# A change to a kernel

A Trainium2 kernel in Tile. Each change is traced through the code before it is run; then its result is given, and at the end why.

## The inputs

From the reference program:

~~~python
D_MODEL = 1024
BATCH = 1
SEQ = 2048
DEPTH = 1
CHUNK = 64
EPS = 1e-6
GDN_HEADS = 4
GDN_DK = 128
GDN_DV = 128
GDN_CONV = 4
GDN_QK = GDN_HEADS * GDN_DK
GDN_W = GDN_HEADS * GDN_DV
MLSTM_HEADS = 4
MLSTM_DH = 64
MLSTM_CONV = 4
MLSTM_W = MLSTM_HEADS * MLSTM_DH
S5_GROUPS = 16
S5_GROUP_CH = 16
S5_STATE = 64
S5_W = S5_GROUPS * S5_GROUP_CH
D_MIX = GDN_W + MLSTM_W + S5_W
D_FF = 2816
FFN_CONV = 3
IN_SPLITS = (GDN_QK, GDN_QK, GDN_W, GDN_W, GDN_HEADS, GDN_HEADS,
             MLSTM_W, MLSTM_W, MLSTM_W, MLSTM_W, MLSTM_HEADS, MLSTM_HEADS,
             S5_W)
D_IN = sum(IN_SPLITS)
kernel_name = 'hybrid_gdn_mlstm_s5_parallel_heads'
_first_inputs = setup_inputs
_narrow_inputs = setup_inputs
~~~

The reference program's inputs, by name, type and shape:

~~~text
x: float32 [1, 2048, 1024]
norm1_w: float32 [1, 1024]
w_in: float32 [1, 1024, 3344]
gdn_conv_w: float32 [1, 4, 1536]
gdn_a_log: float32 [1, 4]
gdn_dt_bias: float32 [1, 4]
gdn_norm_w: float32 [1, 128]
mlstm_conv_w: float32 [1, 4, 512]
mlstm_i_bias: float32 [1, 4]
mlstm_f_bias: float32 [1, 4]
mlstm_norm_w: float32 [1, 64]
s5_lam_re: float32 [1, 16, 64]
s5_lam_im: float32 [1, 16, 64]
s5_log_step: float32 [1, 16, 64]
s5_b_re: float32 [1, 16, 64, 16]
s5_b_im: float32 [1, 16, 64, 16]
s5_c_re: float32 [1, 16, 16, 64]
s5_c_im: float32 [1, 16, 16, 64]
s5_d: float32 [1, 256]
s5_w_glu: float32 [1, 256, 256]
w_out: float32 [1, 1024, 1024]
norm2_w: float32 [1, 1024]
w_up: float32 [1, 1024, 5632]
ffn_conv_w: float32 [1, 3, 5632]
ffn_conv_b: float32 [1, 5632]
w_down: float32 [1, 2816, 1024]
final_norm_w: float32 [1024]
~~~

## The kernel

This version passes the check below. Parts that the changes do not touch are left out, as marked.

~~~python
from contextlib import ExitStack
import concourse.bass as bass
import concourse.tile as tile
from concourse import mybir
from concourse._compat import with_exitstack
F32 = mybir.dt.float32
F32R = mybir.dt.float32r
I32 = mybir.dt.int32
AF = mybir.ActivationFunctionType
ALU = mybir.AluOpType
AX = mybir.AxisListType
SB = bass.MemoryType.SB
PSUM = bass.MemoryType.PSUM
DRAM = bass.MemoryType.DRAM
P = 128
L = 2048
DM = 1024
KD = DM // P
BT = 512
NB = L // BT
NCB = BT // P
H = 4
DFF = 2816
MF = DFF // P
HALF = 1024
EPS = 1e-6
CAP = -1000.0
MAGIC = 12582912.0
NM = 6
LEAD = 4.0
ORDER = ("0123abcdm", "01a2bmc3d", "01ab2m3cd", "01am23bcd")
Q_BUFS, Z_BUFS = 4, 4
C_ID, C_TRI, C_CAPT, C_CAPD, C_MASK, C_UP = 0, 1, 2, 3, 4, 5
C_N = C_UP + 3
def f32(ap):
    return ap.bitcast(F32)
class Clock:
    SEM = 0.26
    DRAIN = {"T": 0.0, "V": 0.12, "A": 0.2, "G": 0.1, "S": 0.0}
    TABLES = {AF.Exp: 1, AF.Silu: 2, AF.Sigmoid: 3, AF.Gelu: 4}
    def __init__(self):
        self.free = {e: 0.0 for e in ("T", "V", "A", "G", "S", "dge", "dma")}
        self.wr, self.rd, self.table, self.slots = {}, {}, None, {}
        self.cold = 0.0
    def size(self, ap):
        n = 1
        for d in ap.shape[1:]:
            n *= d
        return n
# ... lines 50 to 66 left out
    ALL = ((0, 1 << 40),)
    def span(self, ap):
        if ap.space != SB:
            return ap.tensor.name, self.ALL
        dims = sorted((s, n) for s, n in ap.ap[1:] if n > 1 and s)
        size = 1
        while dims and (dims[0][0] <= size or len(dims) > 1 or dims[0][1] > 4):
            s, n = dims.pop(0)
            size += (n - 1) * s
        lo = ap.offset % ap.ap[0][0]
        s, n = dims[0] if dims else (0, 1)
        return ap.tensor.name, tuple((lo + i * s, lo + i * s + size) for i in range(n))
    def after(self, log, span, own, other):
        name, rs = span
        t = 0.0
        for k, (end, by) in log.get(name, {}).items():
            if any(a < hi and lo < b for a, b in k for lo, hi in rs):
                t = max(t, end + own.get(by, other))
        return t
    def note(self, e, op, args, kw):
# ... lines 87 to 114 left out
        for name, rs in outs:
# ... lines 116 to 119 left out
            self.wr[name][rs] = (end, e)
    def last(self, name):
        return max([0.0] + [v[0] for log in (self.wr, self.rd) for v in log.get(name, {}).values()])
    def tile(self, key, bufs, t):
        q = self.slots.setdefault(key, [])
        if len(q) >= bufs:
            self.rd[t.tensor.name] = {self.ALL: (self.last(q[-bufs]), None)}
        q.append(t.tensor.name)
    def slot(self, tag, bufs):
        q = self.slots.get(tag, [])
        return self.last(q[-bufs]) + self.SEM if len(q) >= bufs else 0.0
    def written(self, ap):
        return self.after(self.wr, self.span(ap), {"T": 0.0}, self.SEM)
class Engine:
    def __init__(self, clock, key, eng):
        self.clock, self.key, self.eng = clock, key, eng
    def __getattr__(self, op):
        f = getattr(self.eng, op)
        def call(*args, **kw):
            self.clock.note(self.key, op, args, kw)
            return f(*args, **kw)
        return call
class Pool:
    def __init__(self, clock, pool, name):
        self.clock, self.pool, self.name = clock, pool, name
    def tile(self, shape, dtype, **kw):
        t = self.pool.tile(shape, dtype, **kw)
        if "tag" in kw:
            self.clock.tile(kw["tag"], kw.get("bufs", 1), t)
        return t
class Side:
    def __init__(self, gen):
        self.gen, self.needs = gen, ()
class Hybrid:
    def __init__(self, ctx, tc, ins, cst, out, dbg=None):
        self.ctx, self.tc, self.nc = ctx, tc, tc.nc
        self.ins, self.cst_d, self.out = ins, cst, out
        self.dbg = dbg or {}
        self.clock = Clock()
        self.V, self.A, self.G, self.T, self.S = (
            Engine(self.clock, k, e) for k, e in zip("VAGTS", (tc.nc.vector, tc.nc.scalar, tc.nc.gpsimd,
                                                               tc.nc.tensor, tc.nc.sync)))
    def pool(self, name, side=None, space=None, ctx=None):
        kw = {}
        if side is not None:
            kw["side"] = side
        if space is not None:
            kw["space"] = space
        else:
            kw["reuse_waits"] = "tile"
        p = (ctx or self.ctx).enter_context(self.tc.tile_pool(name=name, bufs=1, **kw))
        return Pool(self.clock, p, "ps" if space == PSUM else name)
    def rsqrt(self, y, x, t):
        V = self.V
        V.tensor_scalar(out=y.bitcast(I32), in0=x.bitcast(I32), scalar1=1, scalar2=None,
                        op0=ALU.logical_shift_right)
        V.tensor_scalar(out=y.bitcast(I32), in0=y.bitcast(I32), scalar1=-1, scalar2=0x5F3759DF,
                        op0=ALU.mult, op1=ALU.add)
        for _ in range(3):
            V.tensor_tensor(out=t, in0=y, in1=y, op=ALU.mult)
            V.scalar_tensor_tensor(out=t, in0=t, scalar=-0.5, in1=x, op0=ALU.mult, op1=ALU.mult)
            V.scalar_tensor_tensor(out=y, in0=t, scalar=1.5, in1=y, op0=ALU.add, op1=ALU.mult)
    def exp(self, y, x, n, r, q, i):
        V = self.V
        V.tensor_scalar(out=y, in0=x, scalar1=-88.0, scalar2=88.0, op0=ALU.max, op1=ALU.min)
        V.tensor_scalar(out=n, in0=y, scalar1=1.4426950408889634, scalar2=MAGIC, op0=ALU.mult, op1=ALU.add)
        V.tensor_scalar(out=n, in0=n, scalar1=MAGIC, scalar2=None, op0=ALU.subtract)
        V.scalar_tensor_tensor(out=r, in0=n, scalar=-0.693359375, in1=y, op0=ALU.mult, op1=ALU.add)
        V.scalar_tensor_tensor(out=r, in0=n, scalar=2.12194440e-4, in1=r, op0=ALU.mult, op1=ALU.add)
        V.tensor_scalar(out=q, in0=r, scalar1=1.0 / 5040, scalar2=None, op0=ALU.mult)
        for c in (1.0 / 720, 1.0 / 120, 1.0 / 24, 1.0 / 6, 0.5, 1.0):
            V.scalar_tensor_tensor(out=q, in0=q, scalar=c, in1=r, op0=ALU.add, op1=ALU.mult)
        V.tensor_scalar(out=i, in0=n, scalar1=127.0, scalar2=8388608.0, op0=ALU.add, op1=ALU.mult)
        V.scalar_tensor_tensor(out=y, in0=q, scalar=1.0, in1=i.bitcast(F32), op0=ALU.add, op1=ALU.mult)
    def setup(self):
        nc, ins, V, A, S = self.nc, self.ins, self.V, self.A, self.S
        cp = self.const = self.pool("const")
        self.dram = self.pool("dram", space=DRAM)
        self.pctx = ExitStack()
        self.ps = self.pool("ps", space=PSUM, ctx=self.pctx)
        self.ident = cp.tile([P, P], F32, name="ident")
        S.dma_start(out=self.ident, in_=self.cst_d[C_ID])
    def params(self):
        nc, ins, V, A, S, cp = self.nc, self.ins, self.V, self.A, self.S, self.const
        rows = cp.tile([P, P], F32, name="rows", tag="rows", bufs=1)
# ... lines 205 to 213 left out
        for _ in range(2):
            self.w_load()
        cst = self.tp.tile([P, C_N - 1, P], F32, name="cst")
# ... lines 217 to 220 left out
        par = self.par = cp.tile([P, P], F32, name="par")
        tp = self.ps.tile([P, 512], F32, tag="sd", bufs=3, name="tp")
        self.T.transpose(out=tp[:, 0:P], in_=rows, identity=self.ident)
        A.activation(out=par, in_=tp[:, 0:P], func=AF.Copy)
        self.n1w = [par[:, k:k + 1] for k in range(8)]
        self.n2w = [par[:, 8 + k:9 + k] for k in range(8)]
        self.gcw = [[par[:, 16 + t * 12 + i:17 + t * 12 + i] for t in range(4)] for i in range(12)]
# ... lines 228 to 231 left out
        self.gb = cp.tile([P, 16], F32, name="gb")
        self.sg = cp.tile([P, 16], F32, name="sg")
        self.na = cp.tile([P, 4], F32, name="na")
# ... lines 235 to 240 left out
        self.al = cp.tile([P, 4], F32, name="al")
        S.dma_start(out=self.al, in_=ins["gdn_a_log"].to_broadcast([P, 4]))
        self.y_d = self.dram.tile([DM, L], F32, name="y_d")
        self.u_d = self.dram.tile([256, 8, 256], F32, name="u_d")
        self.ys_d = self.dram.tile([256, 8, 256], F32, name="ys_d")
        self.x2_d = self.dram.tile([L, DM], F32, name="x2_d")
        self.h2_d = self.dram.tile([KD, P, HALF], F32, name="h2_d")
        self.inj_d, self.toep_d, self.ca_d = [self.dram.tile([P, 16, P], F32, name=nm)
                                              for nm in ("inj_d", "toep_d", "ca_d")]
        self.r8, self.c8, self.s8 = [cp.tile([P, 16], F32, name=nm) for nm in ("r8", "c8", "s8")]
        self.rot_d = self.dram.tile([P, 16, 64], F32, name="rot_d")
        self.s5c = cp.tile([P, 16], F32, name="s5c")
        V.memset(self.s5c, 0.0)
        self.ss2 = cp.tile([P, L // P, 2], F32, name="ss2")
        self.fpar = cp.tile([P, 4, 44], F32, name="fpar")
        self.gr_d = [self.dram.tile([16, P], F32, name=f"gr{b}") for b in range(NB)]
        self.cr_d = [self.dram.tile([16, P], F32, name=f"cr{b}") for b in range(NB)]
    def ffn_params(self):
        T, A, S, ins = self.T, self.A, self.S, self.ins
        yield 30.0
        for j in range(4):
            r = self.const.tile([P, P], F32, tag="rows", bufs=1, name="rows")
            src = ins["ffn_conv_w"][0, j] if j < 3 else ins["ffn_conv_b"][0]
            self.V.memset(r, 0.0)
            S.dma_start(out=r[0:44, :], in_=src.rearrange("(i p) -> i p", p=P))
            yield r, "sd"
            ps = self.ps.tile([P, 512], F32, tag="sd", bufs=3, name="psr")
            T.transpose(out=ps[:, 0:P], in_=r, identity=self.ident)
            A.activation(out=self.fpar[:, j, :], in_=ps[:, 0:44], func=AF.Copy)
    def split(self, hi, lo, w):
        self.A.activation(out=hi, in_=w, func=AF.Copy)
        self.G.tensor_tensor(out=lo, in0=w, in1=f32(hi), op=ALU.subtract)
    def mm(self, out, part, start, stop):
        lh, ll, rh, rl = part
        self.T.matmul(out=out, lhsT=lh, rhs=rh, start=start, stop=False)
        self.T.matmul(out=out, lhsT=lh, rhs=rl, start=False, stop=False)
        self.T.matmul(out=out, lhsT=ll, rhs=rh, start=False, stop=stop)
    def mm3(self, out, parts):
        for k, part in enumerate(parts):
            self.mm(out, part, k == 0, k == len(parts) - 1)
            yield ()
    def phase_a_pools(self):
        rt = "right"
        self.rctx, self.lctx = ExitStack(), ExitStack()
        self.hp = self.pool("hp", side=rt, ctx=self.rctx)
        self.wp = self.pool("wp", side=rt, ctx=self.rctx)
        self.cv = self.pool("cv", side=rt, ctx=self.rctx)
# ... lines 288 to 292 left out
        w_in = self.w_in = self.ins["w_in"][0]
        self.w_order = [c for b in range(NB) for _, _, c in self.ops_a(b)]
        self.w_raw, self.w_rdy = [], []
        self.w_next = 0
        self.ones = self.tp.tile([P, P], F32, name="ones")
        self.V.memset(self.ones, 1.0)
        self.halo, self.hcon, self.htmp = [self.cv.tile([P, 16, 3], F32, name=nm) for nm in ("halo", "hcon", "htmp")]
        self.htap = self.cv.tile([P, 3, 16], F32, name="htap")
        self.Sst = [self.gp.tile([P, P], F32, tag=f"S{h}", bufs=2, name="S") for h in range(H)]
        for t in self.Sst:
            self.V.memset(t, 0.0)
    def x_pool(self):
        self.xctx = ExitStack()
        self.xp = self.pool("xp", side="right", ctx=self.xctx)
    def mlstm_pool(self):
        self.mp = self.pool("mp", ctx=self.lctx)
        self.Cst = self.mp.tile([P, 2, 65], F32, name="Cst")
        self.V.memset(self.Cst, 0.0)
        self.mst = self.mp.tile([P, 4], F32, name="mst", tag="mst", bufs=2)
        self.V.memset(self.mst, 0.0)
        self.ve = self.mp.tile([P, H, 65], F32, name="ve")
        self.V.memset(self.ve[:, :, 64:65], 1.0)
        self.qz = self.mp.tile([P, 2, 2, BT], F32, name="qz")
        self.G.memset(self.qz, 0.0)
    def w_load(self):
        if self.w_next >= len(self.w_order):
            return
        c = self.w_order[self.w_next]
        self.w_next += 1
        t = self.wp.tile([P, KD, P], F32, tag="wr", bufs=2, name="wr")
        if c is None:
            self.G.memset(t, 0.0)
            for j, c0 in enumerate((2048, 3080)):
                self.S.dma_start(out=t[:, :, 8 * j:8 * j + 8],
                                 in_=self.w_in[:, c0:c0 + 8].rearrange("(k p) c -> p k c", p=P))
        else:
            self.S.dma_start(out=t, in_=self.w_in[:, c:c + P].rearrange("(k p) c -> p k c", p=P))
        self.w_raw.append(t)
    def w_split(self):
        while self.w_raw:
            yield self.w_raw[0], lambda: len(self.w_rdy) < 2, "wh", "wl"
            w = self.w_raw.pop(0)
            hi = self.wp.tile([P, KD, P], F32R, tag="wh", bufs=3, name="wh")
            lo = self.wp.tile([P, KD, P], F32R, tag="wl", bufs=3, name="wl")
            self.split(hi, lo, w)
            self.w_rdy.append((hi, lo))
            self.w_load()
    def x_load(self, i):
        xt = self.xp.tile([P, DM], F32, tag="x", bufs=4, name="xt")
        self.S.dma_start(out=xt, in_=self.ins["x"][0, i * P:(i + 1) * P, :])
        self.xq.append(xt)
    def square_sums(self, xt, ss, junk):
        for j in range(2):
            self.A.activation(out=junk, in_=xt[:, j * 512:(j + 1) * 512], func=AF.Square, accum_out=ss[:, j:j + 1])
    def inv_rms(self, out, ss, t):
        V = self.V
        V.tensor_tensor(out=t, in0=ss[:, :, 0], in1=ss[:, :, 1], op=ALU.add)
        V.tensor_scalar(out=t, in0=t, scalar1=1.0 / DM, scalar2=EPS, op0=ALU.mult, op1=ALU.add)
        self.rsqrt(out, t, ss[:, :, 0])
    def x_first(self):
        ss = self.xp.tile([P, NCB, 2], F32, tag="ss", bufs=2, name="ss")
        rs = self.xp.tile([P, 2, NCB], F32, tag="rs", bufs=2, name="rs")
        for t in range(NCB):
            junk = self.xp.tile([P, 512], F32, tag="junk", bufs=1, name="junk")
            self.square_sums(self.xq[t], ss[:, t, :], junk)
            if t % 2:
                self.inv_rms(rs[:, 0, t - 1:t + 1], ss[:, t - 1:t + 1, :], rs[:, 1, t - 1:t + 1])
        for t, x in enumerate(self.xq):
            r = rs[:, 0, t:t + 1]
            if t < 2:
                self.A.activation(out=x, in_=x, func=AF.Copy, scale=r)
            else:
                self.V.tensor_scalar(out=x, in0=x, scalar1=r, scalar2=None, op0=ALU.mult)
        self.xdone = 0
    def x_prep(self, b):
        for tt in range(NCB):
            self.x_load(b * NCB + tt)
            yield 5.0 if b > 1 else 0.0
        ss = self.xp.tile([P, NCB, 2], F32, tag="ss", bufs=2, name="ss")
        rs = self.xp.tile([P, 2, NCB], F32, tag="rs", bufs=2, name="rs")
        for tt in range(NCB):
            junk = self.xp.tile([P, 512], F32, tag="junk", bufs=1, name="junk")
            self.square_sums(self.xq[tt], ss[:, tt, :], junk)
            yield self.xq[tt], 1.0
        self.inv_rms(rs[:, 0, :], ss, rs[:, 1, :])
        for tt in range(NCB):
            yield rs, 0.5
            xt = self.xq[tt]
            self.A.activation(out=xt, in_=xt, func=AF.Copy, scale=rs[:, 0, tt:tt + 1])
        self.xdone = b
    def to_channels(self, xs, k, wcol, hi, lo, psum):
        ps = self.ps.tile([P, 4, P], F32, tag=psum[0], bufs=psum[1], name="psx")
        for j, x in enumerate(xs):
            self.T.transpose(out=ps[:, j, :], in_=x[:, k * P:(k + 1) * P], identity=self.ident)
        flat = ps.rearrange("p a b -> p (a b)")
        self.A.activation(out=hi, in_=flat, func=AF.Copy, scale=wcol)
        self.V.scalar_tensor_tensor(out=lo, in0=flat, scalar=wcol, in1=f32(hi), op0=ALU.mult, op1=ALU.subtract)
    def norm1(self, b, n, ps, w):
        hi = [self.hp.tile([P, BT], F32R, tag=f"hh{k}", name="hh") for k in range(KD)]
        lo = [self.hp.tile([P, BT], F32R, tag=f"hl{k}", name="hl") for k in range(KD)]
        self.hT = (hi, lo)
        prod = self.proj(ps, *w)
        for k in range(KD):
            tag = f"b{(n + 1 + k % 2) % 3}" if b else "sd"
            yield tag, lambda: self.drained >= min(n - 1 + k, n)
            self.to_channels(self.xq, k, self.n1w[k], hi[k], lo[k], (tag, self.bufs[tag]))
            if k > 1:
                yield lo[k - 2]
                next(prod)
        self.xq = []
        if 0 < b < NB - 1:
            self.add_side(self.x_prep(b + 1))
        elif b == 0:
            self.add_side(self.s5_first())
            self.add_side(self.ffn_params())
        yield from prod
    def proj(self, ps, wh, wl):
        hi, lo = self.hT
        yield from self.mm3(ps, [(wh[:, k, :], wl[:, k, :], hi[k], lo[k]) for k in range(KD)])
    def post(self, steps):
        i = self.posts
        self.posts += 1
        yield lambda: self.posted >= i - 1
        yield from steps
        self.posted += 1
    def halo_sums(self):
        V = self.V
        if self.hblock == 1:
            for t in range(3):
                V.tensor_copy(out=self.htap[:, t, 0:12], in_=self.par[:, 16 + t * 12:28 + t * 12])
                V.tensor_copy(out=self.htap[:, t, 12:16], in_=self.par[:, 64 + t * 4:68 + t * 4])
        tap = lambda t, n: self.htap[:, t, :].unsqueeze(2).to_broadcast([P, 16, n])
        V.tensor_tensor(out=self.hcon, in0=self.halo, in1=tap(0, 3), op=ALU.mult)
        for t, n in ((1, 2), (2, 1)):
            V.tensor_tensor(out=self.htmp[:, :, 0:n], in0=self.halo[:, :, t:3], in1=tap(t, n), op=ALU.mult)
            V.tensor_tensor(out=self.hcon[:, :, 0:n], in0=self.hcon[:, :, 0:n], in1=self.htmp[:, :, 0:n], op=ALU.add)
    def conv4(self, b, ps, ci, taps, out):
        V, A = self.V, self.A
# ... lines 431 to 434 left out
        acc = self.cv.tile([P, BT], F32, tag="acc", bufs=3, name="acc")
        A.activation(out=acc, in_=ps, func=AF.Copy, scale=taps[3])
        if b + 1 < NB:
            A.activation(out=self.halo[:, ci, :], in_=ps[:, BT - 3:BT], func=AF.Copy)
        yield acc
        for d in (1, 2, 3):
            V.scalar_tensor_tensor(out=acc[:, d:BT], in0=ps[:, 0:BT - d], scalar=taps[3 - d], in1=acc[:, d:BT],
                                   op0=ALU.mult, op1=ALU.add)
        if b:
            V.tensor_tensor(out=acc[:, 0:3], in0=acc[:, 0:3], in1=self.hcon[:, ci, :], op=ALU.add)
        self.drained += 1
        yield acc
        for o, sl in out:
            A.activation(out=o, in_=acc[sl, :], func=AF.Silu)
    def follow(self, b, kind, i, ps, st):
        A = self.A
        yield ps
        if kind in "qkv":
            t = self.tp.tile([P, BT], F32, tag="g" + kind, bufs=Q_BUFS if kind == "q" else 4, name="g" + kind)
            ci = 4 * "qkv".index(kind) + i
            yield from self.conv4(b, ps, ci, self.gcw[ci], [(t, slice(0, P))])
            st["tiles"][i].append(t)
            return
        if kind == "mq":
            yield from self.conv4(b, ps, 12 + i, self.mcw[i], [(self.qz[0:64, i, 0, :], slice(0, 64)),
                                                            (self.qz[64:128, i, 1, :], slice(64, 128))])
            return
        if kind == "mk":
            yield from self.conv4(b, ps, 14 + i, self.mcw[2 + i], [(st["mk"][:, i, :], slice(0, P))])
            return
        if kind in "gu":
            yield "acc"
            t = self.cv.tile([P, BT], F32, tag="acc", bufs=3, name="gu")
        if kind == "g":
            A.activation(out=t, in_=ps, func=AF.Copy)
            self.add_side(self.gates(b, t, st), True)
        elif kind == "u":
            us = t.rearrange("p (t n) -> p t n", t=8)
            A.activation(out=us, in_=ps.rearrange("p (n t) -> p t n", t=8), func=AF.Copy)
        elif kind == "z":
            t = self.tp.tile([P, BT], F32, tag="gz", bufs=Z_BUFS, name="gz")
            A.activation(out=t, in_=ps, func=AF.Silu)
            st["z"][i].append(t)
        elif kind == "mv":
            A.activation(out=st["mv"][:, i, :], in_=ps, func=AF.Copy)
        else:
            A.activation(out=st["mo"][:, i, :], in_=ps, func=AF.Sigmoid)
            if i == 1:
                self.ml_live.append(Side(self.mlstm(b, st["mk"], st["mv"], st["mo"], st)))
        self.drained += 1
        if kind == "g":
            yield lambda: "s" in st
        elif kind == "u":
            yield t
            self.S.dma_start(out=self.u_d[i * P:(i + 1) * P, :, b * 64:(b + 1) * 64], in_=us)
            if b == NB // 2 - 1 and i == 1:
                self.add_side(self.s5_part([(self.s5_run, (0, 128, 1))]))
            if b == NB - 1 and i == 1:
                self.xctx.close()
                self.add_side(self.s5_part([(self.s5_run, (128, 128, 4)), (self.s5_glu, ())]))
    @staticmethod
    def ops_a(b):
        qkv = [[(n, h, 512 * j + h * P) for j, n in enumerate("qkv")] for h in range(H)]
        z = [[("z", h, 1536 + h * P)] for h in range(H)]
        m = [(n, j, 2056 + 256 * i + j * P) for i, n in enumerate(("mq", "mk", "mv", "mo")) for j in range(2)]
        ops = [("g", 0, None), ("u", 0, 3088), ("u", 1, 3216)]
        unit = {"m": m}
        for h in range(H):
            unit.update({"0123"[h]: qkv[h], "abcd"[h]: z[h]})
        return sum((unit[c] for c in ORDER[b]), ops)
    def main_a(self):
        self.posts = self.posted = self.drained = self.hblock = n = 0
        for b in range(NB):
            st = {"tiles": [[] for _ in range(H)], "z": [[] for _ in range(H)]}
            for kind, i, _ in self.ops_a(b):
                if kind == "q":
                    yield lambda: len(self.gdn_live) < 4
                if kind in "qz":
                    yield lambda: self.y_done > b * H + i - (Q_BUFS if kind == "q" else Z_BUFS)
                if kind == "mq" and i == 0:
                    yield lambda: not self.ml_busy
                    self.ml_busy = True
                    for nm in ("mk", "mv", "mo"):
                        st[nm] = self.mp.tile([P, 2, BT], F32, tag=nm, name=nm)
                yield lambda: self.w_rdy
                w = self.w_rdy.pop(0)
                if kind == "g":
                    yield lambda: self.xdone >= b
                    yield tuple(self.xq)
                tag = f"b{n % 3}"
                yield w[1], tag, lambda: self.drained >= n - 2
                ps = self.ps.tile([P, BT], F32, tag=tag, bufs=1, name="ps" + kind)
                yield from self.norm1(b, n, ps, w) if kind == "g" else self.proj(ps, *w)
                n += 1
                self.add_side(self.post(self.follow(b, kind, i, ps, st)))
                if kind == "v":
                    self.gdn_live.append(Side(self.gdn(b, i, st["tiles"][i], st["z"][i], st)))
    def decay(self):
        w = [self.const.tile([P, 4], F32, name=f"sw{i}") for i in range(3)]
        wi = self.const.tile([P, 4], I32, name="swi")
        self.exp(self.na, self.al, w[0], w[1], w[2], wi)
        self.V.tensor_scalar(out=self.na, in0=self.na, scalar1=-1.0, scalar2=None, op0=ALU.mult)
    def gates(self, b, gs, gt):
        V, A, S, T = self.V, self.A, self.S, self.T
        gp = self.tp
        yield gs, "sd"
        pt = self.ps.tile([P, NCB, P], F32, tag="sd", bufs=3, name="pt")
# ... lines 542 to 545 left out
        tl = lambda nm, dt=F32, bufs=1, s=shp: gp.tile(s, dt, tag="G" + nm, bufs=bufs, name="G" + nm)
# ... lines 547 to 549 left out
        V.tensor_tensor(out=y, in0=y, in1=bc(self.sg), op=ALU.mult)
        V.scalar_tensor_tensor(out=ay, in0=y, scalar=-1.0, in1=y, op0=ALU.mult, op1=ALU.min)
        self.exp(e, ay, n, r, q, ii)
        if b == 0:
# ... lines 554 to 581 left out
        pc = self.ps.tile([P, 512], F32, tag="sd", bufs=3, name="pc")
# ... lines 583 to 588 left out
        R = tl("R", s=[P, 64])
# ... lines 590 to 598 left out
        pr = self.ps.tile([P, 512], F32, tag="sd", bufs=3, name="pr")
        T.transpose(out=pr[0:64, 0:P], in_=R, identity=self.ident)
        rows = tl("rows", s=[P, P])
        V.memset(rows, 0.0)
        V.tensor_copy(out=rows[0:16, :], in_=pr[0:16, 0:P])
        arow = tl("arow", s=[P, P])
        V.tensor_copy(out=arow[32:48, :], in_=pr[32:48, 0:P])
        V.tensor_tensor_scan(out=rows[32:48, :], data0=arow[32:48, :], data1=arow[32:48, :], initial=-3.0e38,
                             op0=ALU.max, op1=ALU.max)
# ... lines 608 to 610 left out
        pq = self.ps.tile([P, 512], F32, tag="sd", bufs=3, name="pq")
# ... lines 612 to 615 left out
    def gdn(self, b, h, tiles, gz, gt):
        V, A, G, T, S = self.V, self.A, self.G, self.T, self.S
        n = b * H + h
        yield lambda: "cmc" in gt and self.e_done >= n - 1 and len(tiles) == 3
        qT, kT, vT = tiles
        gp = self.gp
# ... lines 622 to 624 left out
        big = lambda nm, bufs=2: gp.tile(sh, F32, tag="g_" + nm, bufs=bufs, name="g_" + nm)
        sm = lambda nm, n=NCB: gp.tile([P, n], F32, tag="s_" + nm, bufs=3, name="s_" + nm)
        side = lambda nm: self.ps.tile(sh, F32, tag="sd", bufs=3, name="sd_" + nm)
# ... lines 628 to 631 left out
        E = big("E")
# ... lines 633 to 639 left out
        D, DT = big("D"), big("DT", 3)
        for c in range(NCB):
            V.scalar_tensor_tensor(out=D[:, c, :], in0=E[:, c, :], scalar=gc[:, c:c + 1],
                                   in1=self.cst[C_CAPD], op0=ALU.subtract, op1=ALU.min, reverse0=True)
        e3 = sm("e3")
        V.tensor_tensor(out=e3, in0=E[:, :, P - 1], in1=gc, op=ALU.subtract)
        egc = sm("egc")
        ssq = sm("ssq", 2 * NCB)
        mkj = lambda: gp.tile([P, P], F32, tag="junk", bufs=1, name="junk")
# ... lines 649 to 679 left out
        M = D
# ... lines 681 to 693 left out
        AT = DT
# ... lines 695 to 712 left out
        for lev in range(1, NM):
# ... lines 714 to 722 left out
            W = gp.tile([P, NCB, 64], F32, tag="g_W", bufs=2, name="g_W")
# ... lines 724 to 741 left out
        W = gp.tile([P, NCB, 64], F32, tag="g_W", bufs=2, name="g_W")
# ... lines 743 to 754 left out
        p = self.ps.tile(sh, F32, tag=tag, bufs=1, name=tag)
        for c in range(NCB):
# ... lines 757 to 764 left out
            S1 = kdec[:, c, :] if c + 1 < NCB else gp.tile([P, P], F32, tag=f"S{h}", bufs=2, name="S")
# ... lines 766 to 799 left out
    def mlstm(self, b, kT, vT, og, gt):
        V, A, G, T, S = self.V, self.A, self.G, self.T, self.S
        mp = self.mp
        tl = lambda nm, s, bufs=1: mp.tile(s, F32, tag="m_" + nm, bufs=bufs, name="m_" + nm)
        sh = [P, H, P]
        s1 = tl("s1", [P, 16])
        def rows(c):
            t = tl("Mr", sh, 2)
            S.dma_start(out=t, in_=self.cr_d[b][c * H:(c + 1) * H, :].unsqueeze(0).to_broadcast(sh))
            return t
        Mn = rows(0)
        yield Mn, kT, vT, "sd"
        for c in range(NCB):
# ... lines 813 to 817 left out
            pk = self.ps.tile([P, 512], F32, tag="sd", bufs=3, name="pk")
# ... lines 819 to 836 left out
            mn = mp.tile([P, 4], F32, tag="mst", bufs=2, name="mst")
# ... lines 838 to 849 left out
            pg = self.ps.tile(sh, F32, tag="sd", bufs=3, name="pg")
# ... lines 851 to 855 left out
            pi = self.ps.tile([P, 512], F32, tag="sd", bufs=3, name="pi")
# ... lines 857 to 864 left out
            pn = self.ps.tile([P, 512], F32, tag="sd", bufs=3, name="pn")
# ... lines 866 to 869 left out
            pu = self.ps.tile([P, 512], F32, tag="sd", bufs=3, name="pu")
# ... lines 871 to 900 left out
        for j in range(2):
            yield "sd"
            pt = self.ps.tile([P, NCB, P], F32, tag="sd", bufs=3, name="pty")
# ... lines 904 to 912 left out
    def s5_setup(self, pool):
        V, A, G, T, S, ins = self.V, self.A, self.G, self.T, self.S, self.ins
        NG = 16
        tl = lambda nm, s, dt=F32: pool.tile(s, dt, tag="t_" + nm, name="t_" + nm)
# ... lines 917 to 921 left out
        M, AD, SB = ALU.mult, ALU.add, ALU.subtract
# ... lines 923 to 927 left out
        ctk = lambda nm: pool.tile([P, 4, P], F32, tag="t_ctk", bufs=2, name=nm)
# ... lines 929 to 942 left out
        pp = self.ps.tile([P, 512], F32, tag="sd", bufs=3, name="pp")
        T.transpose(out=pp[:, 0:P], in_=rows, identity=self.ident)
        pc = self.ps.tile([P, 4, P], F32, tag="sd", bufs=3, name="pc")
# ... lines 946 to 1042 left out
        NQ = 4
        for q0 in range(0, NG, NQ):
            sl = slice(q0, q0 + NQ)
            bq = lambda x: x[:, sl].unsqueeze(2).to_broadcast([P, NQ, 16])
            qt = lambda nm, n: pool.tile([P, NQ, n, 16], F32, tag="t_" + nm, bufs=2, name="t_" + nm)
            CA, IT = qt("CA", 9), qt("IT", 8)
# ... lines 1049 to 1059 left out
            for g0 in range(0, NQ, 4):
                yield IT, CA, "sd"
                pi = self.ps.tile([P, 4, P], F32, tag="sd", bufs=3, name="pi")
                pk = self.ps.tile([P, 4, P], F32, tag="sd", bufs=3, name="pk")
# ... lines 1064 to 1069 left out
                KT = ctk("t_KT")
# ... lines 1071 to 1115 left out
        S.dma_start(out=self.rot_d, in_=rot.rearrange("p g i e n -> p g (i e n)"))
    def s5_first(self):
        self.xctx.close()
        c = ExitStack()
        yield from self.s5_setup(self.pool("s5s", side="right", ctx=c))
        c.close()
        self.x_pool()
        yield from self.x_prep(1)
    def s5_run(self, ep, n0, N, QG):
        V, A, G, T, S = self.V, self.A, self.G, self.T, self.S
        M, AD, SB = ALU.mult, ALU.add, ALU.subtract
        more = n0 + N < L // 8
        W = N + 1 if more else N
        NI = -(-W // 16)
        tl = lambda nm, b=1, w=N: ep.tile([P, QG, w], F32, tag="e_" + nm, bufs=b, name="e_" + nm)
        chunks = lambda d, g: d[16 * g:16 * g + 16, :, n0:n0 + N].rearrange("h t n -> t h n")
        def table(nm, b, w, d, g0):
            t = tl(nm, b, w)
            S.dma_start(out=t, in_=d[:, g0:g0 + QG, :])
            return t
        def load(g0):
            U = tl("U", 2)
            for g in range(QG):
                S.dma_start(out=U[:, g, :], in_=chunks(self.u_d, g0 + g))
            return U, table("inj", 2, P, self.inj_d, g0), table("rot", 1, 64, self.rot_d, g0)
        yield 1.0
        nxt = load(0)
        for g0 in range(0, 16, QG):
# ... lines 1144 to 1161 left out
            pi = self.ps.tile([P, QG, N], F32, tag="sd", bufs=3, name="pi")
# ... lines 1163 to 1186 left out
            py = self.ps.tile([P, QG, N], F32, tag="sd", bufs=3, name="py")
# ... lines 1188 to 1194 left out
    def s5_glu(self, ep):
        V, A, T, S = self.V, self.A, self.T, self.S
        NH = 128
        wg = ep.tile([P, 2, 256], F32, name="wg")
        S.dma_start(out=wg, in_=self.ins["s5_w_glu"][0].rearrange("(k p) c -> p k c", p=P))
        yield wg
        for nh in range(2):
            ns = slice(nh * NH, (nh + 1) * NH)
            us, gs = [], []
            for hf in range(2):
                u = ep.tile([P, 8, NH], F32, tag="e_u", bufs=2, name="e_u")
                y = ep.tile([P, 8, NH], F32, tag="e_y", bufs=2, name="e_y")
# ... lines 1207 to 1216 left out
            for mo in range(2):
                yo = ep.tile([P, NH, 8], F32, tag="e_u", bufs=2, name="e_yo")
                for t0 in range(0, 8, 4):
                    pz = self.ps.tile([P, 4, NH], F32, tag="sd", bufs=3, name="pz")
# ... lines 1221 to 1223 left out
                    sg = ep.tile([P, 4, NH], F32, tag="e_sg", bufs=1, name="e_sg")
# ... lines 1225 to 1231 left out
    def s5_part(self, parts):
        yield lambda: not self.s5_busy
        self.s5_busy = True
        for part, args in parts:
            c = ExitStack()
            yield from part(self.pool("s5e", ctx=c), *args)
            c.close()
        self.s5_busy = False
    def w_out_load(self, wo, st):
        raw = []
        def load(k):
            w = st.tile([P, DM], F32, tag="o_w", bufs=2, name="o_w")
            self.S.dma_start(out=w, in_=self.ins["w_out"][0, k * P:(k + 1) * P, :])
            raw.append(w)
        for k in range(2):
            load(k)
        for k in range(KD):
            yield raw[0]
            w = raw.pop(0)
            wh = wo.tile([P, DM], F32R, name=f"woh{k}")
            wl = wo.tile([P, DM], F32R, name=f"wol{k}")
# ... lines 1253 to 1257 left out
    def out_prod(self, xs, y):
        yh, yl = y
        for c in range(2):
# ... lines 1261 to 1265 left out
            ps = self.ps.tile([P, 512], F32, tag=tag, bufs=self.bufs[tag], name="pso")
# ... lines 1267 to 1276 left out
    def part(self, kind):
        return self.fw.tile([P, KD, P], F32R, tag=kind, bufs=4, name=kind)
    def raw(self):
        return self.fw.tile([P, KD, P], F32, tag="f_wr", bufs=2, name="f_wr")
    def mixed(self):
        return self.y_done == NB * H and self.ml_done == NB and len(self.wout) == KD
    def ffn_pools(self):
        self.wctx.close()
        self.lctx.close()
        self.pctx.close()
        self.ps = self.pool("ps2", space=PSUM)
        self.bufs = {"big": 5, "sd": 3, "y": 1, "yh": 2, "yl": 2}
        kp = self.pool("kp", ctx=self.rctx)
        self.h2t = [kp.tile([P, KD, HALF], F32R, name=f"h2{e}") for e in "hl"]
        self.h2 = [[t[:, k, :] for k in range(KD)] for t in self.h2t]
        self.fw = self.pool("fw", ctx=self.rctx)
        self.op = self.pool("op", ctx=self.octx)
        self.ffn_plan()
    def out_proj(self):
# ... lines 1296 to 1299 left out
        def y_ahead():
            for i in range(n):
                yield lambda: i < 2 or i - 2 in read
                yield (lambda: self.y_done >= (i // NCB + 1) * H and self.ml_done > i // NCB), "y"
                y = oe.tile([P, KD, P], F32, tag="y", bufs=1, name="y")
                S.dma_start(out=y, in_=self.y_d[:, i * P:(i + 1) * P].rearrange("(k p) t -> p k t", p=P))
                yield y, "yh", "yl"
                yh, yl = [oe.tile([P, KD, P], F32R, tag=nm, bufs=2, name=nm) for nm in ("yh", "yl")]
                self.split(yh, yl, y)
                ys.append((yh, yl))
        def x_ahead():
            for i in range(n):
                yield lambda: i == 0 or i - 1 in free or self.early is not None
                if self.early is None:
                    x = oe.tile([P, DM], F32, tag="xe", bufs=1, name="xe")
                else:
# ... lines 1316 to 1319 left out
                    x = self.op.tile([P, DM], F32, tag="o_x", bufs=2, name="o_x")
                S.dma_start(out=x, in_=self.ins["x"][0, i * P:(i + 1) * P, :])
                xs.append((x, self.early is not None))
        def after(i, x, late, junk):
# ... lines 1324 to 1328 left out
            if late:
                yield ss, 0.3
                rs = self.op.tile([P, 2], F32, tag="n_rs", bufs=4, name="n_rs")
# ... lines 1332 to 1335 left out
        def again(e):
            yield lambda: e == 0 or e - 1 in free
            if e:
                rs = self.op.tile([P, 2, e], F32, name="rs2")
                self.inv_rms(rs[:, 0, :], self.ss2[:, 0:e, :], rs[:, 1, :])
            for i in range(e):
                x = oe.tile([P, DM], F32, tag="xe", bufs=1, name="xe")
                S.dma_start(out=x, in_=self.x2_d[i * P:(i + 1) * P, :])
                yield x
                yield from self.norm2(i, x, rs[:, 0, i:i + 1])
# ... lines 1346 to 1363 left out
    def norm2(self, i, x, r):
        self.A.activation(out=x, in_=x, func=AF.Copy, scale=r)
        t0 = i * P % HALF
        for j in range(0, KD, 4):
            yield x, "sd"
            ps = self.ps.tile([P, 4, P], F32, tag="sd", bufs=3, name="psx")
            for k in range(4):
                self.T.transpose(out=ps[:, k, :], in_=x[:, (j + k) * P:(j + k + 1) * P], identity=self.ident)
            h = self.op.tile([P, 4, P], F32, tag="n_h", bufs=2, name="n_h")
# ... lines 1373 to 1380 left out
    class Weights:
        def __init__(self, k, order):
            self.k, self.order, self.n = k, order, 0
            self.rawq, self.rdy = [], []
        def load(self):
            if self.n >= len(self.order) or len(self.rawq) >= 2:
                return
            kind, m = self.order[self.n]
            self.n += 1
            t, k = self.k.raw(), self.k
            if kind == "u":
                k.S.dma_start(out=t, in_=k.ins["w_up"][0][:, m * P:(m + 1) * P].rearrange("(k p) c -> p k c", p=P))
            else:
                k.S.dma_start(out=t.rearrange("p k c -> p (k c)"), in_=k.ins["w_down"][0][m * P:(m + 1) * P, :])
            self.rawq.append(t)
        def split(self):
            if not self.rawq:
                return
            w = self.rawq.pop(0)
            hi, lo = self.k.part("f_wh"), self.k.part("f_wl")
            self.k.split(hi, lo, w)
            self.rdy.append((hi, lo))
            self.load()
        def ahead(self, n):
            if len(self.rdy) < n:
                self.split()
        def take(self, n):
            while len(self.rdy) < n:
                self.split()
            r, self.rdy = self.rdy[:n], self.rdy[n:]
            return r
    def ffn_plan(self):
        self.groups = [[m, m + 1] for m in range(0, MF, 2)]
        NH = L // HALF
# ... lines 1415 to 1423 left out
        for kind, hf, i in jobs:
            order += [("u", i), ("u", MF + i)] if kind == "U" else [("d", m) for m in self.groups[i]]
        self.fws = self.Weights(self, order)
    def up_prod(self, wh, wl, q):
        hh, hl = self.h2
        yield wl, "big"
        ps = self.ps.tile([P, BT], F32, tag="big", bufs=5, name="psf")
        qq = slice(q * BT, (q + 1) * BT)
        yield from self.mm3(ps, [(wh[:, k, :], wl[:, k, :], hh[k][:, qq], hl[k][:, qq]) for k in range(KD)])
        return ps
    def up_first(self):
        self.u0 = []
        for side in range(2):
            (wh, wl), = self.fws.take(1)
            for q in range(2):
                self.u0.append((yield from self.up_prod(wh, wl, q)))
                self.fws.ahead(2)
    def ffn(self, fp):
        V, A, G, T, S, ins = self.V, self.A, self.G, self.T, self.S, self.ins
        NT, NH, groups, ws = HALF // P, L // HALF, self.groups, self.fws
        fnw = fp.tile([P, DM], F32, name="fnw")
        S.dma_start(out=fnw, in_=ins["final_norm_w"].unsqueeze(0).to_broadcast([P, DM]))
        halo = fp.tile([P, 44, 2], F32, name="f_halo")
        V.memset(halo, 0.0)
        hh, hl = self.h2
        acc, mids, d_done = {}, {}, [0] * NH
        def acc_load(hf, t):
            a = fp.tile([P, DM], F32, tag="f_acc", bufs=NT, name="f_acc")
            S.dma_start(out=a, in_=self.x2_d[hf * HALF + t * P:hf * HALF + (t + 1) * P, :])
            acc[hf, t] = a
        hq = []
        def h_load(k):
            x = fp.tile([P, HALF], F32, tag="f_hx", bufs=2, name="f_hx")
            S.dma_start(out=x, in_=self.h2_d[k])
            hq.append(x)
        def h_next():
            for k in range(KD):
                x = hq.pop(0)
                A.activation(out=hh[k], in_=x, func=AF.Copy)
                (G if k % 3 == 2 else V).tensor_tensor(out=hl[k], in0=x, in1=f32(hh[k]), op=ALU.subtract)
                if k + 2 < KD:
                    h_load(k + 2)
                yield 3.0
            self.h2_done = True
        def final_sums(hf, todo):
            for ts in ((0, 1, 2, 3), (4, 5), (6, 7)):
                n = len(ts)
                ss = fp.tile([P, 4, 2], F32, tag="f_ss", bufs=4, name="f_ss")
                rs = fp.tile([P, 2, 4], F32, tag="f_rs", bufs=4, name="f_rs")
                for j, t in enumerate(ts):
                    a = acc[hf, t]
                    for c in range(2):
                        yield lambda: d_done[hf] > 2 * t + c
                        yield a
                        junk = fp.tile([P, 512], F32, tag="f_junk", bufs=1, name="f_junk")
# ... lines 1479 to 1484 left out
        def finals(hf, todo):
            out = self.out[0, hf * HALF:(hf + 1) * HALF, :]
            for i in range(NT):
# ... lines 1488 to 1491 left out
                if hf + 1 < NH:
                    ot = fp.tile([P, DM], F32, tag="f_ot", bufs=2, name="f_ot")
# ... lines 1494 to 1508 left out
        for kind, hf, i in self.jobs:
            if kind == "U":
# ... lines 1511 to 1516 left out
                for side in range(2):
# ... lines 1518 to 1520 left out
                    for q in range(2):
# ... lines 1522 to 1526 left out
                        rw = fp.tile([P, BT + 2], F32, tag="f_raw", bufs=2, name="f_raw")
                        cv = fp.tile([P, BT], F32, tag="f_cv", bufs=4, name="f_cv")
# ... lines 1529 to 1538 left out
                mh = fp.tile([P, HALF], F32R, tag="f_mh", bufs=4, name="f_mh")
                ml = fp.tile([P, HALF], F32R, tag="f_ml", bufs=4, name="f_ml")
# ... lines 1541 to 1550 left out
            else:
# ... lines 1552 to 1558 left out
                for t in range(NT):
                    tt = slice(t * P, (t + 1) * P)
                    yield lambda: (hf, t) in acc
                    for c in range(2):
# ... lines 1563 to 1565 left out
                        ps = self.ps.tile([P, 512], F32, tag=tag, bufs=self.bufs[tag], name="psd")
# ... lines 1567 to 1572 left out
                    if t in (1, 3):
                        ws.ahead(2)
    def add_side(self, gen, first=False):
        self.misc.insert(0 if first else len(self.misc), Side(gen))
    def active(self):
        return self.misc + self.gdn_live[:3] + self.ml_live
# ... lines 1579 to 1593 left out
    def step(self, sd):
        self.cur = sd
        try:
            y = next(sd.gen)
        except StopIteration:
            for q in (self.gdn_live, self.ml_live, self.misc):
                if sd in q:
                    q.remove(sd)
            return False
        sd.needs = y if isinstance(y, tuple) else (y,)
        sd.at = max(self.now, self.clock.free["T"])
        return True
# ... lines 1606 to 1620 left out
    def finish_sides(self, cond=lambda: True):
        self.drive(None, cond)
    def run(self):
        self.now = 0.0
        self.bufs = {"b0": 1, "b1": 1, "b2": 1, "sd": 3, "sq0": 1, "sq1": 1, "e_X": 1, "acc": 3, "wh": 3, "wl": 3,
                     "y": 1, "yh": 2, "yl": 2}
# ... lines 1627 to 1632 left out
        self.xq, self.xdone = [], -1
# ... lines 1634 to 1650 left out
        self.bufs = {"big": 5, "sd": 3}
# ... lines 1652 to 1655 left out
def kernel_body(ctx: ExitStack, tc: tile.TileContext, *aps, dbg=None):
    names = _INS
    ins = dict(zip(names, aps[:len(names)]))
    cst, out = aps[len(names)], aps[len(names) + 1]
    k = Hybrid(ctx, tc, ins, cst, out, dbg)
    with tc.manual_schedule():
        k.run()
        if dbg:
            dbg(k)
        k.rctx.close()
_INS = ['x', 'norm1_w', 'w_in', 'gdn_conv_w', 'gdn_a_log', 'gdn_dt_bias', 'gdn_norm_w',
# ... lines 1667 to 1670 left out
_OUTS = [((1, 2048, 1024), 'float32')]
# ... lines 1672 to 1687 left out
def kernel(**inputs):
# ... lines 1689 to 1695 left out
    for name in _INS + ["const"]:
        a = _constants() if name == "const" else _np.ascontiguousarray(inputs[name])
        arrays[f"in_{name}_dram"] = a
        args.append(nc.dram_tensor(f"in_{name}_dram", a.shape, _mybir.dt.from_np(a.dtype), kind="ExternalInput").ap())
    for i, (shape, dtype) in enumerate(_OUTS):
        dt = _mybir.dt.from_np(_np.dtype(dtype))
        args.append(nc.dram_tensor(f"out_{i}_dram", shape, dt, kind="ExternalOutput").ap())
# ... lines 1703 to 1708 left out
~~~

## The check

Each version is built for the chip and then run in the instruction-level simulator with its race detector on. The run must end, and the outputs must be finite and agree with the reference within bounds. A version can fail by a data race, a semaphore race, a deadlock, NaN or inf, wrong values, a read of memory that it has not written, or a refusal by the build. The simulator fills memory that was never written with NaN and refuses most reads of bytes that still belong to an earlier tile. Tile gives a tile its slot at its first write; tiles of one tag take their slots in the order in which the code first writes them, while other ready work may be reordered; a deadlock over slots is found when the kernel is built.

## Change 1, to the kernel above

~~~diff
--- before.py
+++ after.py
@@ -293,7 +293,7 @@
         w_in = self.w_in = self.ins["w_in"][0]
         self.w_order = [c for b in range(NB) for _, _, c in self.ops_a(b)]
         self.w_raw, self.w_rdy = [], []
-        self.w_next = 0
+        self.w_next = self.w_two = 0
         self.ones = self.tp.tile([P, P], F32, name="ones")
         self.V.memset(self.ones, 1.0)
         self.halo, self.hcon, self.htmp = [self.cv.tile([P, 16, 3], F32, name=nm) for nm in ("halo", "hcon", "htmp")]
@@ -330,7 +330,7 @@
         self.w_raw.append(t)
     def w_split(self):
         while self.w_raw:
-            yield self.w_raw[0], lambda: len(self.w_rdy) < 2, "wh", "wl"
+            yield self.w_raw[0], lambda: len(self.w_rdy) + self.w_two < 2, "wh", "wl"
             w = self.w_raw.pop(0)
             hi = self.wp.tile([P, KD, P], F32R, tag="wh", bufs=3, name="wh")
             lo = self.wp.tile([P, KD, P], F32R, tag="wl", bufs=3, name="wl")
@@ -387,25 +387,62 @@
         flat = ps.rearrange("p a b -> p (a b)")
         self.A.activation(out=hi, in_=flat, func=AF.Copy, scale=wcol)
         self.V.scalar_tensor_tensor(out=lo, in0=flat, scalar=wcol, in1=f32(hi), op0=ALU.mult, op1=ALU.subtract)
-    def norm1(self, b, n, ps, w):
-        hi = [self.hp.tile([P, BT], F32R, tag=f"hh{k}", name="hh") for k in range(KD)]
-        lo = [self.hp.tile([P, BT], F32R, tag=f"hl{k}", name="hl") for k in range(KD)]
+    def norm1(self, n, ps, w):
+        hi, lo = self.h_tiles()
         self.hT = (hi, lo)
         prod = self.proj(ps, *w)
         for k in range(KD):
-            tag = f"b{(n + 1 + k % 2) % 3}" if b else "sd"
-            yield tag, lambda: self.drained >= min(n - 1 + k, n)
-            self.to_channels(self.xq, k, self.n1w[k], hi[k], lo[k], (tag, self.bufs[tag]))
+            yield "sd", lambda: self.drained >= min(n - 1 + k, n)
+            self.to_channels(self.xq, k, self.n1w[k], hi[k], lo[k], ("sd", self.bufs["sd"]))
             if k > 1:
                 yield lo[k - 2]
                 next(prod)
         self.xq = []
-        if 0 < b < NB - 1:
+        self.add_side(self.s5_first())
+        self.add_side(self.ffn_params())
+        yield from prod
+    def h_tiles(self):
+        return ([self.hp.tile([P, BT], F32R, tag=f"hh{k}", name="hh") for k in range(KD)],
+                [self.hp.tile([P, BT], F32R, tag=f"hl{k}", name="hl") for k in range(KD)])
+    def norm_next(self, b, n):
+        hi, lo = [], []
+        self.hN = (hi, lo)
+        tags = [f"b{n % 3}" if k in (0, 2, 4) else "sd" for k in range(KD)]
+        yield lambda: self.xdone >= b and self.drained >= n - 2
+        yield tuple(self.xq)
+        for k in range(KD):
+            yield tags[k], lambda: self.kdone > k
+            hi.append(self.hp.tile([P, BT], F32R, tag=f"hh{k}", name="hh"))
+            lo.append(self.hp.tile([P, BT], F32R, tag=f"hl{k}", name="hl"))
+            self.to_channels(self.xq, k, self.n1w[k], hi[k], lo[k], (tags[k], self.bufs[tags[k]]))
+        self.xq = []
+        if b < NB - 1:
             self.add_side(self.x_prep(b + 1))
-        elif b == 0:
-            self.add_side(self.s5_first())
-            self.add_side(self.ffn_params())
-        yield from prod
+    def proj_next(self, ps, wh, wl):
+        hi, lo = self.hT = self.hN
+        yield lambda: len(lo) > 4
+        for k in range(KD):
+            yield lambda: len(lo) > k
+            yield lo[k]
+            self.mm(ps, (wh[:, k, :], wl[:, k, :], hi[k], lo[k]), k == 0, k == KD - 1)
+    def last_two(self, b, n, ops, take, follow):
+        pr = []
+        self.kdone = 0
+        for j, (kind, i) in enumerate(ops):
+            w, ps = yield from take(kind, i, n + j)
+            pr.append((kind, i, ps, self.proj(ps, *w)))
+            self.w_two = j
+            if j == 0:
+                self.add_side(self.norm_next(b + 1, n + 2), True)
+        for k in range(KD):
+            for p in pr:
+                yield next(p[3])
+            self.kdone = k + 1
+        self.w_two = 0
+        for kind, i, ps, g in pr:
+            for _ in g:
+                pass
+            follow(kind, i, ps)
     def proj(self, ps, wh, wl):
         hi, lo = self.hT
         yield from self.mm3(ps, [(wh[:, k, :], wl[:, k, :], hi[k], lo[k]) for k in range(KD)])
@@ -506,7 +543,7 @@
         self.posts = self.posted = self.drained = self.hblock = n = 0
         for b in range(NB):
             st = {"tiles": [[] for _ in range(H)], "z": [[] for _ in range(H)]}
-            for kind, i, _ in self.ops_a(b):
+            def take(kind, i, n):
                 if kind == "q":
                     yield lambda: len(self.gdn_live) < 4
                 if kind in "qz":
@@ -518,17 +555,31 @@
                         st[nm] = self.mp.tile([P, 2, BT], F32, tag=nm, name=nm)
                 yield lambda: self.w_rdy
                 w = self.w_rdy.pop(0)
-                if kind == "g":
+                if n == 0:
                     yield lambda: self.xdone >= b
                     yield tuple(self.xq)
+                if b and kind == "g":
+                    yield lambda: len(self.hN[1]) > 4
                 tag = f"b{n % 3}"
                 yield w[1], tag, lambda: self.drained >= n - 2
-                ps = self.ps.tile([P, BT], F32, tag=tag, bufs=1, name="ps" + kind)
-                yield from self.norm1(b, n, ps, w) if kind == "g" else self.proj(ps, *w)
-                n += 1
+                return w, self.ps.tile([P, BT], F32, tag=tag, bufs=1, name="ps" + kind)
+            def follow(kind, i, ps):
                 self.add_side(self.post(self.follow(b, kind, i, ps, st)))
                 if kind == "v":
                     self.gdn_live.append(Side(self.gdn(b, i, st["tiles"][i], st["z"][i], st)))
+            ops = [op[:2] for op in self.ops_a(b)]
+            last = ops[-2:] if b < NB - 1 else []
+            for kind, i in ops[:len(ops) - len(last)]:
+                w, ps = yield from take(kind, i, n)
+                if kind == "g":
+                    yield from self.norm1(n, ps, w) if b == 0 else self.proj_next(ps, *w)
+                else:
+                    yield from self.proj(ps, *w)
+                n += 1
+                follow(kind, i, ps)
+            if last:
+                yield from self.last_two(b, n, last, take, follow)
+                n += 2
     def decay(self):
         w = [self.const.tile([P, 4], F32, name=f"sw{i}") for i in range(3)]
         wi = self.const.tile([P, 4], I32, name="swi")
~~~

### Trace

1. The hunks in order.
 - `phase_a_pools`: adds the counter `w_two = 0`.
 - `w_split`: the limit on ready weights becomes `len(self.w_rdy) + self.w_two < 2` (tags wh, wl, bufs=3).
 - `norm1` serves block 0 only and takes its transposes in `sd`. `h_tiles` creates the hh/hl tiles.
 - `norm_next` is a side that writes the next block's hh0..7 and hl0..7 (one slot each) through banks `b{n%3}` and `sd`.
 - `proj_next` is the g product over lists that are still filling.
 - `last_two` interleaves the last two products of blocks 0..2 by k, and counts in `kdone`.
 - `main_a`: `take` and `follow` become local functions, and `n` grows by 2 after `last_two`.

2. Which operations are the last two? ORDER[0] ends in "m": mo0, mo1. ORDER[1] ends in "3d": v3, z3. ORDER[2] ends in "cd": z2, z3. Block 3 has `last = []`, and `ops[:len(ops) - 0]` is the whole list. Each block has 3+12+4+8 = 27 operations, so n is 25 and 26 in block 0, and g of block 1 is n = 27. `n += 2` after 25 gives 27, so the count stays in step.

3. Generators. `take` contains yields and returns `(w, ps)`, and `w, ps = yield from take(...)` receives the pair. `self.proj(ps, *w)` starts only at its first `next`, when `hT` is still the current block's; only `proj_next` later moves it. Eight `next` calls issue mm for k = 0..7, and the final `for _ in g` issues no matmul. The start flag falls at k = 0 and stop at k = 7 for each. The two open groups lie in different banks, `b{25%3}` = b1 and `b{26%3}` = b2, so one group's start cannot clear the other's bits (the Trainium skill's PSUM page limits that clearing to the bank and quadrants written).

4. Could `norm_next` overwrite hh{k} before its last reader? It holds at `yield tags[k], lambda: self.kdone > k`. `kdone = k + 1` is set after both `next(p[3])` calls for that k. For k = 0 all six matmuls reading hi[0] and lo[0] are issued first; for k = 7 the same holds at kdone = 8. Every earlier product of the block was issued whole. The new tile's first write therefore follows all old readers in program order, and the slot reuse wait covers completion.

5. The transpose banks. The call passes n+2 = 27, so k = 0, 2, 4 use b0. Its last product owner is operation 24. The gate is `self.drained >= n - 2` = 25, that is, operations 0..24 drained. Posts of 25 and 26 are added only after both products, so before that a count of 25 can mean nothing but 0..24. Each psx is [P,4,P] fp32, 2 KiB, one bank. ACT and then VectorE read it, both issued in the same `to_channels` call before the next tile of that tag.

6. Could the g product take b0 before transposes 0, 2, 4? `take` waits on `len(self.hN[1]) > 4`. `lo.append` for k = 4 is followed by `to_channels` without a yield, so all three uses are issued. The remaining transposes use `sd`. No cycle follows: k = 5..7 need only sd slots and kdone = 8, which has been reached.

7. Is `hN` present and fresh when tested? `norm_next` sets it on its first step, before its first yield, and is put first in `misc` after the first take. A new Side has `needs = ()`. Sixteen yields of the interleaved products lie between its insertion and the next g. A never-stepped side would leave block 1 without the attribute and block 2 with old lists of 8. The loop in `drive` is left out, but a side with no needs over that many turns gives no reason to be skipped.

8. `proj_next` reads `lo[k]` only after `len(lo) > k`, then yields the tile itself. Append and writes are in one step, so no unwritten tile is read. Later products see full lists, since `hT` holds the same list objects.

9. x tiles. `norm_next(1)` waits for `xdone >= 1`, set by `s5_first` through `x_prep(1)`. It then empties `xq` and adds `x_prep(2)`; `norm_next(2)` adds `x_prep(3)`; `norm_next(3)` adds none. A new `x_prep` starts only after the old list is dropped. `self.xctx.close()` in block 3 follows u, after g's k = 7, so every x reader is issued.

10. Weight slots. At j = 0 one weight is held and two may be ready: three of three. At j = 1 two are held, and `self.w_two = j` limits ready ones to one: three. The assignment comes after `take`, however, and `take` pops before its last `yield w[1], tag, ...`. In that yield w_two is 0. If w27 was already ready, w_rdy has length 1 and the test 1 + 0 < 2 allows w28 as a fourth tile over unread w25. That would block ACT on matmuls standing later in the PE queue, while transposes there wait on ACT: a cycle.

11. Can the window be met? w27 needs the slot of w24, whose last read ends product 24. `slot` gives that end plus 0.26, and the first take begins right after product 24 was issued. With no main product between the takes, two takes that go through at once leave w27 unsplit; w_two then becomes 1 and only w27 may follow. The window needs a wait in the first or the second take. `drained >= 24` for mo1 concerns operations a whole product earlier. For z3 in blocks 1 and 2, `y_done > 3` and `y_done > 7` could wait before the pop, letting w27's counterpart be split. A fourth split must then run at the one yield after the pop. Whether it does lies in `drive` and `ready`, left out. This stays open as a possible deadlock, not one shown.

12. Progress of the second take. z3 of block 1 wants gdn indices 0..3 done, all of block 0, whose v and z were followed already. Block 2 wants indices up to 7, all of block 1. None needs the held products. `kdone` at 0 stalls only `norm_next`, which holds no slot while waiting. mo1's follow starts mlstm before block 1's mq asks for `not self.ml_busy`.

13. Operands. ACT and VectorE read PSUM and write SBUF as in the former `to_channels`, with one PSUM tensor input on VectorE. No pool grows: the hh/hl tags keep one slot.

14. Weighing. The riskiest new access, rewriting hh{k} while two products run, is closed by `yield tags[k], lambda: self.kdone > k`. The bank reuse is closed by `drained >= n - 2`. What remains is the late `w_two` assignment, which needs a particular interleaving that the printed lines do not establish. A pass is the likelier forecast, with a build deadlock as the alternative.

Verdict before the run: it passes the check (chance of passing: 70 in 100).

### Result

The version passed the check. It also gave the right result on a Trainium2 chip.

## Why change 1 passed

A near version deadlocked:

~~~text
DeadlockException: Deadlock detected!
Tile wr_8781 (needed by I-8782, InstDMACopy from kernel.py::140) is waiting for a slot of tag 'wr' (without tag= or offset=, a tile's tag is its name) of pool 'wp' (bufs=2); all of that tag's slots are held by wr_8648, wr_8683.
Tile wh_8777 (needed by I-8779, InstActivation from kernel.py::140) is waiting for a slot of tag 'wh' (without tag= or offset=, a tile's tag is its name) of pool 'wp' (bufs=3); all of that tag's slots are held by wh_8538, wh_8644, wh_8679.
Tile pu_8867 (needed by I-8868, InstMatmult from kernel.py::140) is waiting for a slot of tag 'sd' of pool 'ps' (bufs=3); all of that tag's slots are held by pn_8861, psx_8848, sd_o_8804.
[cut]
~~~

From that version to this one:

~~~diff
--- before.py
+++ after.py
@@ -294,5 +294,5 @@
         self.w_order = [c for b in range(NB) for _, _, c in self.ops_a(b)]
         self.w_raw, self.w_rdy = [], []
-        self.w_next = 0
+        self.w_next = self.w_two = 0
         self.ones = self.tp.tile([P, P], F32, name="ones")
         self.V.memset(self.ones, 1.0)
@@ -331,5 +331,5 @@
     def w_split(self):
         while self.w_raw:
-            yield self.w_raw[0], lambda: len(self.w_rdy) < 2, "wh", "wl"
+            yield self.w_raw[0], lambda: len(self.w_rdy) + self.w_two < 2, "wh", "wl"
             w = self.w_raw.pop(0)
             hi = self.wp.tile([P, KD, P], F32R, tag="wh", bufs=3, name="wh")
@@ -432,4 +432,5 @@
             w, ps = yield from take(kind, i, n + j)
             pr.append((kind, i, ps, self.proj(ps, *w)))
+            self.w_two = j
             if j == 0:
                 self.add_side(self.norm_next(b + 1, n + 2), True)
@@ -438,4 +439,5 @@
                 yield next(p[3])
             self.kdone = k + 1
+        self.w_two = 0
         for kind, i, ps, g in pr:
             for _ in g:
~~~

The weak place is the three-slot weight tags. `last_two` holds two popped (wh, wl) pairs while most of their matmuls are not yet issued, so only one more pair fits. After the second take `self.w_two = j` makes it 1, and `len(self.w_rdy) + self.w_two < 2` then allows one ready pair: 2 + 1 = 3. After both products are issued through k = 7, `self.w_two = 0` restores the old limit.

The near version tested only `len(self.w_rdy) < 2`, so 2 held + 2 ready = 4 pairs could be asked for. Its message shows that: wh_8777, needed by the activation I-8779, waits while wh_8538, wh_8644 and wh_8679 hold all three slots. The cycle is likely this: I-8779 waits for the oldest pair's unissued matmuls; those stand behind I-8868 on TensorE, which waits for an `sd` slot for pu_8867; one of the holders pn_8861, psx_8848, sd_o_8804 needs work queued behind I-8779. The message names the waits, not those queue positions.

The deciding rule comes from the code and the message: held plus ready pairs must not exceed `bufs=3` when a split is issued ahead of the matmuls that free its slot and those matmuls stand behind TensorE work that needs work queued behind the split. In the kernel before the change one pair was held, so 1 + 2 = 3.

The trace in hindsight. The forecast was right. Step 10 decided it: it counted held plus ready pairs against three slots and described the ACT and PE cycle that the near version's message likely shows. The result settles the doubt of steps 10 and 11: the late `w_two` assignment, after `take` has popped, caused no deadlock in the built schedule. Whether another schedule could meet that window is not run. Step 7 guessed that `drive` steps the new side before `hN` is read, and step 11 stopped at the left-out `drive` and `ready`. Step 14 named the `hh` rewrite as riskiest, while the near version broke at the weight slots. Step 10's window stands in the passing version and led to no deadlock there; whether a fourth split was ever issued in it is not shown.

To carry over. When a change keeps several popped tiles of one tag waiting for later reads, recount held plus prefetched tiles against `bufs`, and check that the prefetch test counts the held ones at every yield.
